# A change to a kernel

A Trainium2 kernel in raw Bass. Each change is traced through the code before it is run; then its result is given, and at the end why.

## The inputs

From the reference program:

~~~python
D_MODEL = 1024
BATCH = 1
SEQ = 512
DEPTH = 2
DEC_BATCH = 1
DEC_SEQ = 32
PAST_LEN = 1024
CHUNK = 64
KEY_BLOCK = 16
N_AB = (DEPTH + 1) // 2
N_C = DEPTH // 2
D_A = D_MODEL
P_A = 64
H_A = D_A // P_A
N_A = 128
G_A = 2
CONV_K = 4
CONV_DIM_A = D_A + 2 * G_A * N_A
H_B = 4
DK_B = D_MODEL // 2 // H_B
DV_B = D_MODEL // H_B
GLA_LOWRANK = 16
GLA_GATE_NORM = 16.0
HGRN_EXPAND = 128
H_C = D_MODEL // HGRN_EXPAND
DK_C = HGRN_EXPAND
DV_C = D_MODEL // H_C
D_C = H_C * DK_C
D_FF = 2816
EPS = 1e-6
TINY = 1e-30
IN_AB = D_A + CONV_DIM_A + H_A + 2 * H_B * DK_B + 2 * H_B * DV_B + GLA_LOWRANK
IN_C = 2 * D_C + 2 * H_C * DV_C
F32 = jnp.float32
kernel_name = 'hybrid_ssd_gla_hgrn2_macaron_stream'
~~~

The reference program's inputs, by name, type and shape:

~~~text
x_prompt: float32 [1, 512, 1024]
x_sample: float32 [1, 32, 1024]
state_ssm: float32 [1, 1, 16, 64, 128]
state_conv: float32 [1, 1, 3, 1536]
state_gla: float32 [1, 1, 4, 128, 256]
state_hgrn: float32 [1, 1, 8, 128, 128]
norm_ffn1: float32 [2, 1024]
ffn1_w_gu: float32 [2, 1024, 5632]
ffn1_w_down: float32 [2, 2816, 1024]
norm_mix: float32 [2, 1024]
ab_w_in: float32 [1, 1024, 5664]
ssm_conv_w: float32 [1, 4, 1536]
ssm_conv_b: float32 [1, 1536]
ssm_dt_bias: float32 [1, 16]
ssm_a_log: float32 [1, 16]
ssm_d: float32 [1, 16]
ssm_norm_w: float32 [1, 1024]
gla_w_gk: float32 [1, 16, 512]
gla_b_gk: float32 [1, 512]
gla_norm_w: float32 [1, 256]
ab_w_out: float32 [1, 2048, 1024]
c_w_in: float32 [1, 1024, 4096]
hgrn_lb_logits: float32 [1, 1024]
hgrn_norm_w: float32 [1, 128]
c_w_out: float32 [1, 1024, 1024]
norm_ffn2: float32 [2, 1024]
ffn2_w_gu: float32 [2, 1024, 5632]
ffn2_w_down: float32 [2, 2816, 1024]
norm_final: float32 [1024]
~~~

## The kernel

This version passes the check below. Parts that the changes do not touch are left out, as marked.

~~~python
from contextlib import ExitStack
import concourse.bass as bass
from concourse import mybir
F = mybir.dt.float32
FR = mybir.dt.float32r
I32 = mybir.dt.int32
ALU = mybir.AluOpType
ACT = mybir.ActivationFunctionType
ds = bass.ds
P = 128
D = 1024
KT = D // P
# ... lines 13 to 18 stand in the diff
FF = 2816
FT = FF // P
GROUPS = [(0, 12), (12, 10)]
# ... lines 22 to 35 left out
OPEN = 5
ORDER = [OPEN] + list(range(OPEN)) + list(range(OPEN + 1, KT))
# ... lines 38 to 43 left out
        for g, (_, nf) in enumerate(GROUPS):
# ... lines 45 to 64 left out
def build(nc, a, o):
    phases, unit_rows = dense_plan()
    plan = {name: (u, n, k) for name, u, n, k in phases}
    with ExitStack() as ctx:
        def sem(name):
            return ctx.enter_context(nc.semaphore(name))
        def at(name, shape, offset, dt=F):
            return nc.alloc_sbuf_tensor_at(name, [P] + list(shape), dt, offset=offset)
        def place(name, shape, where, dt=F):
            off, n = where[0], 4
            for s in shape:
                n *= s
            where[0] += (n + 63) // 64 * 64
            assert where[0] <= nc.sbuf_usable_end, (name, where[0], nc.sbuf_usable_end)
            return at(name, shape, off, dt)
        w = [(nc.sbuf_base + 63) // 64 * 64]
# ... lines 81 to 86 stand in the diff
        whi = [place(f"whi{s}", [12, P], w, FR) for s in range(2)]
        wlo_at = [w[0] + s * 12 * P * 4 for s in range(2)]
        wlo = [place(f"wlo{s}", [12, P], w, FR) for s in range(2)]
        RS = place("RS", [T], w)
        LR = place("LR", [T], w)
        HSS = at("HSS", [D], w[0])
        SQ = place("SQ", [T], w)
        ACC = place("ACC", [T], w)
        assert 2 * T >= D
# ... lines 96 to 103 left out
        free = w[0]
        w = [free]
        xin = place("xin", [NC + 1, D], w)
        rows = place("rows", [3, P], w)
        SSQ = place("SSQ", [NC + 1], w)
        RCOL = place("RCOL", [NC + 1], w)
        DG = place("DG", [NC + 1, P], w)
        SQX = place("SQX", [D], w)
        WIDE = place("WIDE", [5, P], w)
# ... lines 113 to 124 stand in the diff
        keep_ab = w[0]
        yh_at = w[0]
        YH = place("YH", [KT, T], w, FR)
        DTK = at("DTK", [7, NC + 1, HA], yh_at)
        ROWS = at("ROWS", [T], yh_at + T * 4)
# ... lines 130 to 135 stand in the diff
        SZ = place("SZ", [2, T], w)
        XE = [place(f"XE{b}", [TP + 2 * (TS + 3)], w) for b in range(2)]
# ... lines 138 to 141 left out
        HIO = at("HIO", [KT, P], h0_at)
# ... lines 143 to 163 left out
        def scan_memory(tag, start, nv):
# ... lines 165 to 173 left out
            m["rh"], m["rm"] = LR, ACC
            m["si"] = at(tag + "si", [nv * P], raw_at[2] + 8 * P * 4)
# ... lines 176 to 181 left out
            return m
        GM = scan_memory("g_", keep_ab, 2)
        w = [GM["end"]]
        ON = place("ON", [KT, T], w)
# ... lines 186 to 200 stand in the diff
            return x[:, ds(m, 1), :].rearrange("p a t -> p (a t)")
        names = """hi_ready lo_ready unit_done pair_read consts_made vec_psum vec_ready x_psum h_ready
            xh_ready xl_ready sq_ready acc_done ms_ready rs_ready gate_scaled silu_done act_made ah_ready al_ready
# ... lines 204 to 206 left out
            y_weighted yh_ready yl_ready h0_psum h0_landed h0_ready hout_copied hout_stored scan_consts_made st_ready gk_psum pre_act forget_made clamped logs_made q_made g_taken far_placed att_ready last_done last_read b_ready e1_ready
            kd_exp kd_ready gk_read tree_diff tree_exp tree_made turned turned_read level_psum level_placed
            kv_psum s_ready o_psum o_copied o_mean o_rstd o_scaled oh_ready head_out s0_landed sp_stored ss_stored
            g_scaled gs_ready go_made goh_ready gol_ready squares_added gate_weights_clear gate_weights_landed step_exp yt_psum yt_copied x_cleared first_rows rows_late vec_late late_ready rs_col rs_diag rs_psum yf_ready y_col y_rs y_scaled ya_scaled""".split()
        S = {n: sem(n) for n in names}
# ... lines 212 to 223 left out
        def loop(e, lo, hi, body):
            if hi - lo >= 2:
                with engines[e].Fori(lo, hi) as i:
                    body(i)
            elif hi - lo == 1:
                body(lo)
        block = ctx.enter_context(nc.Block())
        @block.sync
        def _(sp):
# ... lines 233 to 298 left out
            def decay_rows(j):
                if j:
                    sp.wait_ge(S["y_psum"], j)
                sp.dma_start(LM[:, :, :, :].rearrange("p e c t -> p e (c t)"),
                             cum_rows[2 * j:2 * j + 2, 0:TP].unsqueeze(0).broadcast_to([P, 2, TP])).then_inc(S["lm_landed"], 16)
# ... lines 304 to 309 left out
            for b in range(2 * KT):
                col = (COL_XBC, COL_Z)[b % 2] + b // 2 * P
                load(u0 + b, (u0 + b) % 4, win[:, :, col:col + P], KT).then_inc(raw_landed[(u0 + b) % 4], 16)
                if b == 1:
# ... lines 314 to 317 left out
                    sp.dma_start(LMS[0:TS, :, :], cum_rows[:, TP:T].unsqueeze(0).broadcast_to([TS, HA, TS])).then_inc(S["lms_landed"], 16)
# ... lines 319 to 331 left out
            for n, (dst, src) in enumerate(((o["ssm_p"], HIO), (o["ssm_s"], HSIO))):
                sp.wait_ge(S["hout_copied"], n + 1)
                for e in range(2):
                    sp.dma_start(dst.rearrange(ssm, e=2)[e * PA:(e + 1) * PA], src[e * PA:(e + 1) * PA, :, :]).then_inc(S["hout_stored"], 16)
# ... lines 336 to 355 left out
            for k, c in enumerate((0, 1, 2, NC)):
                sp.wait_ge(S["y_scaled"], k + 1)
                dst = o["y_p"][0, c * CH:(c + 1) * CH, :] if c < NC else o["y_s"][0]
                sp.dma_start(dst, yout[0:CH if c < NC else TS, c, :]).then_inc(y_stored, 16)
# ... lines 360 to 363 left out
        def _(pool):
# ... lines 365 to 404 left out
            pool.wait_ge(S["unit_done"], plan["ab_heads"][0] + CREDIT)
# ... lines 406 to 410 left out
        def _(act):
# ... lines 412 to 414 left out
            def hi(ps, i, k):
# ... lines 416 to 419 left out
                A(whi[ps % 2][:, 0:k, :], raw[ps % 4][:, 0:k, :], ACT.Copy).then_inc(S["hi_ready"], 1)
            def run(name, evac, begun=False):
                u0, n, k = plan[name]
                steps = max(n // 4, 1)
                def body(i, skip=False):
                    for b in range(min(4, n)):
                        if b or not skip:
                            hi(u0 + b + 2, i, k)
                        evac(i, b)
                if begun:
                    body(0, True)
                loop("act", 1 if begun else 0, steps - 1, body)
                i = steps - 1
                for b in range(min(4, n)):
                    ahead = u0 + 4 * i + b + 2
                    if ahead < len(unit_rows):
                        hi(ahead, 0, unit_rows[ahead])
                    evac(i, b)
            def x_high(e, m, turn, final=False):
                hold("act", S["h_ready"], turn + (e * KT + 1))
                if not final:
                    A(tile(XH, m), tile(H, m), ACT.Copy, scale=vec[:, ds(m + NORM_COL[e], 1)]).then_inc(S["xh_ready"], 1)
            def x_square(e, m, turn):
                hold("act", S["acc_done"], turn + (9 * e - 8))
                A(SQ[:, :], tile(H, m), ACT.Square).then_inc(S["sq_ready"], 1)
# ... lines 445 to 447 left out
            def rms(e, name=None):
# ... lines 449 to 457 left out
                A(RS[:, :], LR[:, :], ACT.Exp, scale=-0.5).then_inc(S["rs_ready"], 1)
            hidden = [0]
            def ffn(tag, e, name=None, final=False):
                for g, (f0, nf) in enumerate(GROUPS):
                    base = hidden[0]
                    def up(i, b):
                        if b % 2 == 0:
                            hold("act", S["gate_scaled"], 2 * i + (base + b // 2 + 1))
                            A(TG[:, :], TG[:, :], ACT.Silu).then_inc(S["silu_done"], 1)
                        else:
                            hold("act", S["act_made"], 2 * i + (base + b // 2 + 1))
                            A(tile(AH, 2 * i + b // 2), AV[:, :], ACT.Copy).then_inc(S["ah_ready"], 1)
# ... lines 470 to 480 left out
            def last_outs(name, e):
# ... lines 482 to 498 left out
                A(yout[:, 3, :], yout[:, 3, :], ACT.Copy, scale=YRS[:, 3:4]).then_inc(S["ya_scaled"], 1)
# ... lines 500 to 507 left out
            def first_x(m):
                act.wait_ge(S["h_ready"], m + 1)
                A(XH[:, m, :], H[:, m, :], ACT.Copy, scale=vec[:, V_F1 + m:V_F1 + m + 1]).then_inc(S["xh_ready"], 1)
            def first_w(u):
                act.wait_ge(raw_landed[u], 16)
                A(whi[u][:, 0:KT, :], raw[u][:, 0:KT, :], ACT.Copy).then_inc(S["hi_ready"], 1)
# ... lines 514 to 538 left out
            A(RCOL[:, :], RCOL[:, :], ACT.Exp, scale=-0.5).then_inc(S["rs_col"], 1)
            hi(2, 0, KT)
            act.wait_ge(S["rs_psum"], 1)
            A(RS[:, :], PM[:, 0:2, :].rearrange("p s t -> p (s t)")[:, 0:T], ACT.Copy).then_inc(S["rs_ready"], 1)
# ... lines 543 to 552 left out
            ub, ux, uy = plan["ab_bc"][0], plan["ab_xz"][0], plan["ab_outy0"][0]
# ... lines 554 to 565 left out
            def first_tap(k):
                act.wait_ge(S["row_placed"], k + 1)
                act.drain()
                A(XLAST[:, 0:6 * NXT].rearrange("p (s r c) -> p c s r", s=2, r=3)[:, CONV[k], :, :],
                  XE[k % 2][:, TP:TP + 2 * (TS + 3)].rearrange("p (s r) -> p s r", s=2)[:, :, 0:3], ACT.Copy).then_inc(S["last_rows"], 1)
                A(CV[k % 2][:, :], XE[k % 2][:, 0:T + 3], ACT.Identity, scale=vec[:, V_CW + CONV[k]:V_CW + CONV[k] + 1],
                  bias=vec[:, V_CB + CONV[k]:V_CB + CONV[k] + 1]).then_inc(S["first_tap"], 1)
            def conv_silu(k):
                dst = BC[:, k, :] if k < 4 else XX[:, k % 2, :]
                act.wait_ge(S["conv_ready"], k + 1)
                A(dst[:, 0:TP], CV[k % 2][:, 0:TP], ACT.Silu)
                A(dst[:, TP:T], CV[k % 2][:, TP + 3:T + 3], ACT.Silu).then_inc(S["xc_ready"], 1)
# ... lines 578 to 604 left out
            def decays(j):
                A(LM[:, :, :, :], LM[:, :, :, :], ACT.Exp, scale=-1.0).then_inc(S["lm_exp"], 1)
# ... lines 607 to 627 left out
            def y_rstd(g):
# ... lines 629 to 631 left out
                A(RY[:, :], RY[:, :], ACT.Exp, scale=-0.5).then_inc(S["y_rstd"], 1)
            def y_high(m):
                act.wait_ge(S["y_weighted"], m + 1)
                A(YH[:, m, :], Y[:, m, :], ACT.Copy).then_inc(S["yh_ready"], 1)
# ... lines 636 to 714 left out
            def heads(name, nh, m, g0, scale, t0):
# ... lines 716 to 726 left out
                def store_states(j):
                    dst = lambda which: o[state_name + which][0, 0][j:j + 1, :, :].rearrange("h k v -> k (h v)")
                    act.dma_start(dst("_p"), m["s"][:, NC - 1, :]).then_inc(S["sp_stored"], 16)
                    act.dma_start(dst("_s"), m["s"][:, NC, :]).then_inc(S["ss_stored"], 16)
# ... lines 731 to 762 left out
                def decay(j):
                    act.wait_ge(S["b_ready"], j + g0 + 1)
                    A(e1[:, :], bw[:, :], ACT.Exp, scale=scale).then_inc(S["e1_ready"], 1)
                def end_decay(j):
                    for c in range(NC + 1):
                        t0, t1 = c * CH, (c + 1) * CH if c < NC else T
# ... lines 769 to 771 left out
                def exps(j, lo, up):
                    for n in range(lo, up):
                        act.wait_ge(S["tree_diff"], (LV - 2) * (j + g0) + (n + 1))
                        t = TP if n < 2 else T
                        A(m["xl"][:, n, 0:t], m["xl"][:, n, 0:t], ACT.Exp, scale=scale).then_inc(S["tree_exp"], 1)
# ... lines 777 to 781 left out
                def turned(j):
                    act.wait_ge(S["turned"], (nv + 1) * (j + 1) + t0)
                    for v in range(nv + 1):
                        if v < nv:
                            dst = m["vt"][:, :, v * P:(v + 1) * P]
                            A(dst[:, 0:NC, :], PM[:, 2 * v, :].rearrange("p (c k) -> p c k", c=NC), ACT.Copy)
                            A(dst[:, NC, :], PM[:, 2 * v + 1, 0:P], ACT.Copy)
                        else:
                            A(m["kt"][:, 0:3, :], PM[:, 1, P:4 * P].rearrange("p (c k) -> p c k", c=3), ACT.Copy)
                            rest = PM[:, 3, P:3 * P].rearrange("p (c k) -> p c k", c=2) if gla else PM[:, 2:4, HT:HT + P]
                            A(m["kt"][:, 3:NC + 1, :], rest, ACT.Copy)
                    act.drain().then_inc(S["turned_read"], 1)
                def far(j):
# ... lines 795 to 797 left out
                    for e in range(2):
                        at0 = 64 * e
# ... lines 800 to 818 left out
                def rstd(j):
                    act.wait_ge(S["o_mean"], j + g0 + 1)
                    if not gla and j + 1 < nh:
                        act.wait_ge(S["turned"], (nv + 1) * (j + 2) + t0)
                    A(two(m["rh"][:, :]), PM[:, 0:2, 0:HT] if gla else PM[:, 2:4, 0:HT], ACT.Ln, scale=1.0 / (nv * P), bias=eps[:, 0:1])
                    act.drain()
                    A(m["rh"][:, :], m["rh"][:, :], ACT.Exp, scale=-0.5).then_inc(S["o_rstd"], 1)
                def out_hi(j):
                    if not gla:
                        act.wait_ge(S["o_scaled"], j + 1)
                        A(COH[:, j, :], m["o"][:, 0, :], ACT.Copy).then_inc(S["oh_ready"], 1)
# ... lines 830 to 900 left out
            def gated_hi(m):
                act.wait_ge(S["go_made"], m + 1)
                A(GOH[:, m, :], ON[:, m, :], ACT.Copy).then_inc(S["goh_ready"], 1)
# ... lines 904 to 934 left out
            def last_hgrn():
# ... lines 936 to 954 left out
                def square(turn):
                    act.wait_ge(S["acc_done"], max(turn - 1, 0) + (9 * 5 - 8))
                    A((SQ, CM["e1"])[turn % 2][:, :], H[:, ORDER[turn], :], ACT.Square).then_inc(S["sq_ready"], 1)
# ... lines 958 to 988 left out
        def _(dve):
            TT, STT, TSC = dve.tensor_tensor, dve.scalar_tensor_tensor, dve.tensor_scalar
            def lo(u):
                k = unit_rows[u]
                dve.wait_ge(S["hi_ready"], u + 1)
                TT(wlo[u % 2][:, 0:k, :], raw[u % 4][:, 0:k, :],
                   whi[u % 2][:, 0:k, :].bitcast(F), ALU.subtract).then_inc(S["lo_ready"], 1)
            def lo_ahead(u0, b, i, k, last):
# ... lines 997 to 1003 left out
                TT(wlo[u % 2][:, 0:k, :], raw[u % 4][:, 0:k, :],
                   whi[u % 2][:, 0:k, :].bitcast(F), ALU.subtract).then_inc(S["lo_ready"], 1)
            def run(name, evac):
                u0, n, k = plan[name]
                def body(i, last=False):
                    for b in range(4):
                        hold("dve", S["unit_done"], 4 * i + (u0 + b + 1 + CREDIT))
                        evac(4 * i + b, u0 + b, b)
                        lo_ahead(u0, b, i, k, last)
                loop("dve", 0, n // 4 - 1, body)
                body(n // 4 - 1, True)
# ... lines 1015 to 1021 left out
            def x_low(e, m, turn):
                hold("dve", S["xh_ready"], turn + (e * KT + 1))
                STT(tile(XL, m), tile(H, m), vec[:, ds(m + NORM_COL[e], 1)], tile(XH, m).bitcast(F),
                    ALU.mult, ALU.subtract).then_inc(S["xl_ready"], 1)
            def sum_square(e, turn):
                hold("dve", S["sq_ready"], turn + (e * KT - 7))
                TT(ACC[:, :], ACC[:, :], SQ[:, :], ALU.add)
                dve.drain().then_inc(S["acc_done"], 1)
            def x_out(e, m, final=False):
                if not final:
                    x_low(e, m, m)
                sum_square(e, m)
# ... lines 1034 to 1042 stand in the diff
                        if final:
                            if m >= 2:
                                dve.wait_ge(S["yt_psum"], m - 1)
                            TSC(YF[:, m % 2, :], H[:, m, :], vec[:, V_FIN + m:V_FIN + m + 1], None, ALU.mult).then_inc(S["yf_ready"], 1)
                        x_out(e, m, final)
                return evac
            hidden = [0]
            def ffn(tag, e, final=False, begun=False):
                if not begun:
                    lo(plan[f"{tag}_up0"][0] + 2)
                dve.wait_ge(S["rs_ready"], e)
                for g, (f0, nf) in enumerate(GROUPS):
# ... lines 1055 to 1065 stand in the diff
                            for b in range(2):
                                hold("dve", S["unit_done"], 4 * i + (u0 + 2 * t + b + 1 + CREDIT))
                                up(None, u0 + b, b)
# ... lines 1069 to 1071 left out
                            TT(AV[:, :], TG[:, :], TU[:, :], ALU.mult).then_inc(S["act_made"], 1)
                            dve.drain()
                            hold("dve", S["ah_ready"], 2 * i + (base + t + 1))
                            TT(tile(AL, 2 * i + t), AV[:, :], tile(AH, 2 * i + t).bitcast(F), ALU.subtract).then_inc(S["al_ready"], 1)
# ... lines 1076 to 1091 left out
            dve.sem_inc(S["pair_read"], CREDIT)
# ... lines 1093 to 1126 left out
            dve.memset(XE[0][:, 0:3], 0.0)
            dve.memset(XE[1][:, 0:3], 0.0)
# ... lines 1129 to 1132 left out
            def small(m, ps, b):
                TT(two(DTG[0:64, :]), pair(ps)[0:64], two(RS[0:64, :]), ALU.mult)
                dve.drain().then_inc(S["pair_read"], 1)
                dve.sem_inc(S["dt_in"], 1)
# ... lines 1137 to 1147 stand in the diff
                lo(ps + 2)
            def taps(k):
                e, cv = XE[k % 2], CV[k % 2]
                dve.wait_ge(S["first_tap"], k + 1)
                for n in range(1, 4):
                    col = V_CW + CONV[k] + NXT * n
                    last = STT(cv[:, :], e[:, n:n + T + 3], vec[:, col:col + 1], cv[:, :], ALU.mult, ALU.add)
# ... lines 1155 to 1157 left out
            def gate_row(m):
                ps = ux + 2 * m + 1
                dve.wait_ge(S["unit_done"], ps + 1 + CREDIT)
                TT(two(SZ[:, m % 2, :]), pair(ps), two(RS[:, :]), ALU.mult).then_inc(S["z_scaled"], 1)
                dve.drain().then_inc(S["pair_read"], 1)
# ... lines 1163 to 1170 left out
            def dt_plus():
                dve.wait_ge(S["dt_exp"], 1)
                TSC(U, E_, 1.0, None, ALU.add).then_inc(S["dt_plus"], 1)
# ... lines 1174 to 1279 left out
            def y_low(m):
                dve.wait_ge(S["yh_ready"], m + 1)
                TT(YL[:, m, :], Y[:, m, :], YH[:, m, :].bitcast(F), ALU.subtract).then_inc(S["yl_ready"], 1)
            def part(b):
                dve.wait_ge(S["unit_done"], uy + b + 1 + CREDIT)
# ... lines 1285 to 1363 left out
            def heads(name, nh, m, g0, weights, first, t0):
# ... lines 1365 to 1368 left out
                scale = 1.0 / 16.0
# ... lines 1370 to 1375 left out
                def units(h, b):
                    dve.wait_ge(S["unit_done"], 4 * h + (u0 + b + 1 + CREDIT))
                    if gla:
                        dst = (q_of(h), k_of(h), m["vw"][:, 0, 0:T], m["vw"][:, 1, 0:T])[b]
                        v = b - 2
                    else:
                        dst = (m["qr"][:, :], m["fr"][:, 0, :], m["vw"][:, 0, 0:T], m["gr"][:, :])[b]
                        v = 0 if b == 2 else -1
                    if v >= 0 and h:
                        dve.wait_ge(S["turned"], t0 + (nv + 1) * (h - 1) + v + 1)
# ... lines 1386 to 1389 left out
                    if gla and b == 0:
                        STT(two(dst), pair(u0 + b), float(P) ** -0.5, two(RS[:, :]), ALU.mult, ALU.mult).then_inc(S["st_ready"], 1)
                    else:
                        TT(two(dst), pair(u0 + b), two(RS[:, :]), ALU.mult).then_inc(S["st_ready"], 1)
                    dve.drain().then_inc(S["pair_read"], 1)
# ... lines 1395 to 1452 left out
                def add_squares(j):
                    if gla:
                        dve.wait_ge(S["o_copied"], j + 1)
                        TT(m["sq"][:, 0, :], m["sq"][:, 0, :], m["sq"][:, 1, :], ALU.add).then_inc(S["squares_added"], 1)
# ... lines 1457 to 1480 left out
                def out(j):
                    dve.wait_ge(S["o_rstd"], j + g0 + 1)
                    for v in range(nv):
                        dst = ON[:, 2 * j + v, :] if gla else m["o"][:, v, :]
# ... lines 1485 to 1510 left out
                dve.wait_ge(S["scan_consts_made"], first)
# ... lines 1512 to 1561 left out
            def gate(m):
                dve.wait_ge(S["unit_done"], plan["ab_g"][0] + m + 1 + CREDIT)
                TT(two(GG[:, m % 2, :]), pair(plan["ab_g"][0] + m), two(RS[:, :]), ALU.mult).then_inc(S["g_scaled"], 1)
                dve.drain().then_inc(S["pair_read"], 1)
# ... lines 1566 to 1569 left out
            def gated_lo(m):
                dve.wait_ge(S["goh_ready"], m + 1)
                TT(GOL[:, m, :], ON[:, m, :], GOH[:, m, :].bitcast(F), ALU.subtract).then_inc(S["gol_ready"], 1)
# ... lines 1573 to 1616 left out
            def last_hgrn():
                u0 = plan["c_open"][0]
                def part(m):
                    dve.wait_ge(S["unit_done"], u0 + m + 1 + CREDIT)
                    STT(two(H[:, m, :]), pair(u0 + m), 1.0, two(H[:, m, :]), ALU.mult, ALU.add)
                    dve.drain().then_inc(S["pair_read"], 1)
# ... lines 1623 to 1642 left out
                def whole(m, ps):
                    dve.wait_ge(S["unit_done"], ps + 1 + CREDIT)
                    residual(5, 1.0, False)(m, ps, 0)
                    dve.sem_inc(S["h_ready"], 1)
                def last_row(m):
                    if m < OPEN - 1:
                        dve.wait_ge(S["last_done"], m + 1)
                    else:
                        dve.wait_ge(S["unit_done"], plan["c_last"][0] + 1 + CREDIT)
                    STT(two(H[:, m, :]), PM[:, 2 * (m % 2):2 * (m % 2) + 2, 0:HT], 1.0, two(H[:, m, :]), ALU.mult, ALU.add)
                    dve.drain().then_inc(S["last_read" if m < OPEN - 1 else "pair_read"], 1)
# ... lines 1654 to 1699 left out
            TSC(LB[:, 3, :], LB[:, 2, :], -1.0, 1.0, ALU.mult, ALU.add)
# ... lines 1701 to 1703 left out
            ffn("l1f2", 6, final=True)
            dve.wait_ge(S["y_rs"], 1)
            for c in (0, 1, 2, NC):
                n = CH if c < NC else TS
                TSC(yout[0:n, c, :], yout[0:n, c, :], YRS[0:n, c:c + 1], None, ALU.mult).then_inc(S["y_scaled"], 1)
# ... lines 1709 to 1748 stand in the diff
                def before(p, r):
                    if p < 2:
                        pe.wait_ge((hs, ls)[p], (hbase, lbase)[p] + r + 1)
                return before
            def mean_square(e):
                pe.wait_ge(S["acc_done"], 9 * e)
                for s in range(2):
                    last = mm(PM[:, s, 0:HT], ones[:, :], ACC[:, s * HT:(s + 1) * HT], start=True, stop=True)
                last.then_inc(S["ms_ready"], 1)
            def x_parts(e):
                return parts_of(S["xh_ready"], S["xl_ready"], e * KT, e * KT)
            hidden = [0]
            def turn_out(m):
# ... lines 1762 to 1766 left out
                    pe.transpose(PM[:, b, c * P:(c + 1) * P], YF[:, m % 2, c * CH:(c + 1) * CH], ident[:, :])
                pe.transpose(PM[0:TS, b + 1, 0:P], YF[:, m % 2, TP:T], ident[:, :]).then_inc(S["yt_psum"], 1)
# ... lines 1769 to 1786 stand in the diff
            for n in range(WARM):
                pe.transpose(PD[:, 0, 0:P], ident[:, :], ident[:, :])
            pe.wait_ge(S["first_rows"], 16)
            mm(PD[:, 2, 0:16], rows[0:16, 0, :], ident[0:16, 0:16], start=True, stop=True).then_inc(S["vec_psum"], 1)
            pe.wait_ge(S["x_cleared"], 1)
            def turn_x(m):
# ... lines 1793 to 1801 left out
                mm(PM[:, b + 1, 0:TS], xin[:, NC, m * P:(m + 1) * P], ident[:, 0:TS], start=True, stop=True).then_inc(S["x_psum"], 1)
            def high_rows(u, r):
                if r == 0:
# ... lines 1805 to 1819 stand in the diff
                pe.wait_ge(S["h_ready"], KT)
                pe.wait_ge(S["rs_diag"], 1)
                for c in range(NC):
                    mm(PM[:, 0, c * P:(c + 1) * P], ones[:, :], DG[:, c, :], start=True, stop=True)
                mm(PM[:, 1, 0:TS], ones[0:TS, :], DG[0:TS, NC, 0:TS], start=True, stop=True).then_inc(S["rs_psum"], 1)
# ... lines 1825 to 1846 left out
                high_rows(1, r)
            low_rows(0, 6, KT)
# ... lines 1849 to 1871 stand in the diff
                for m in range(KT):
                    last = pe.transpose(PM[:, m // 4, (m % 4) * P:(m % 4 + 1) * P], H0[:, m, :], ident[:, :])
                last.then_inc(S["h0_psum"], 1)
            def dt_turn():
                pe.wait_ge(S["dt_in"], 1)
                for c in range(NC + 1):
                    t1 = min((c + 1) * CH, T)
                    last = mm(PM[0:t1 - c * CH, 2, c * HA:(c + 1) * HA], DTG[0:HA, c * CH:t1], ident[0:HA, 0:HA], start=True, stop=True)
                last.then_inc(S["dt_turned"], 1)
            def dt_sums():
# ... lines 1882 to 1885 left out
                mm(PM[:, 3, n + NC * HA:2 * n], ones[0:TS, :], dta[0:TS, NC, :], start=True, stop=True).then_inc(S["dct_psum"], 1)
# ... lines 1887 to 1915 left out
            def turn(j):
# ... lines 1917 to 1921 left out
                pe.transpose(PM[0:TS, 3, 0:P], XX[:, j % 2, TP:T], ident[:, :]).then_inc(S["x_turned"], 1)
            def products(j):
# ... lines 1924 to 1926 left out
                mm(PM[:, 3, 0:P], BT[:, NC, j // 4, :], XDE[:, NC, :], start=True, stop=True).then_inc(S["bx_psum"], 1)
            def mean(g):
                pe.wait_ge(S["y_summed"], 3 * g + 3)
                mm(PM[:, 0, :], ones[:, :], SQY[:, 0, 0:TP], start=True, stop=True)
                mm(PM[:, 1, 0:TS], ones[:, :], SQY[:, 0, TP:T], start=True, stop=True).then_inc(S["y_mean"], 1)
# ... lines 1932 to 1999 left out
            pe.transpose(PM[:, 1, P:2 * P], XLAST[:, :], ident[:, :])
            mean(1)
# ... lines 2002 to 2008 stand in the diff
                gla = nv == 2
                vt, kt, att, ac, s, si = (m[x] for x in ("vt", "kt", "att", "ac", "s", "si"))
                def logits(j):
                    if gla:
                        if j:
                            pe.wait_ge(S["gk_read"], j)
                        for e in range(2):
                            last = mm(PM[:, 2 + e, 512 - HT:512], WGK[0:64, j * P:(j + 1) * P], DTG[0:64, e * HT:(e + 1) * HT], start=True, stop=True)
                        last.then_inc(S["gk_psum"], 1)
                def turns(j):
# ... lines 2019 to 2022 left out
                    for v in range(nv):
# ... lines 2024 to 2026 left out
                        pe.transpose(PM[:, 2 * v + 1, 0:P], m["vw"][:, v, TP:TPAD], ident[:, :]).then_inc(S["turned"], 1)
# ... lines 2028 to 2030 left out
                    for c in range(3, NC + 1):
                        dst = PM[:, 3, (c - 2) * P:(c - 1) * P] if gla else PM[:, c - 1, HT:HT + P]
                        last = pe.transpose(dst, m["kd"][:, c * CH:(c + 1) * CH], ident[:, :])
                    last.then_inc(S["turned"], 1)
                def level(j, n):
# ... lines 2036 to 2045 left out
                    else:
                        l = m["xl"][:, n, :] if n < LV - 2 else m["kw"][:, j % 2, :]
                        r = m["xl"][:, n, :] if n < LV - 1 else m["qw"][:, j % 2, :]
                        bank, at0 = 2 + (n - 2) // 3, 160 * ((n - 2) % 3)
# ... lines 2050 to 2077 left out
                def squares(j):
# ... lines 2079 to 2081 left out
                    for e in range(2):
                        last = mm(PM[:, e if gla else 2 + e, 0:HT], ones[:, :], m["sq"][:, 0, e * HT:(e + 1) * HT], start=True, stop=True)
# ... lines 2084 to 2089 left out
                        level(j, n)
                def tree_end(j):
                    for n in range(5, LV):
# ... lines 2093 to 2105 stand in the diff
                    if gla:
                        part(h, 0, 0, KT)
                        if h >= 2:
# ... lines 2109 to 2131 left out
                    outputs(h - 1, h + 1)
                rows(nh, 4, 0, 5)
# ... lines 2134 to 2161 stand in the diff
                    pe.wait_ge(S["lo_ready"], ps + 1 + CREDIT)
                if q >= 2:
                    pe.wait_ge(S["last_read"], q - 1)
                for p, (wt, x) in enumerate(((whi, COH), (whi, COL), (wlo, COH))):
                    for e in range(2):
                        last = mm(PM[:, 2 * (q % 2) + e, 0:HT], wt[ps % 2][:, q, :], x[:, KT - 1, e * HT:(e + 1) * HT],
                                  start=(p == 0), stop=(p == 2))
                last.then_inc(S["last_done" if q < OPEN - 1 else "unit_done"], 1)
# ... lines 2170 to 2179 stand in the diff
            for c in range(NC + 1):
                n = CH if c < NC else TS
                last = mm(PD[0:n, 0, c:c + 1], ACC[:, c * CH:c * CH + n], ones[:, 0:1], start=True, stop=True)
# ... lines 2183 to 2205 left out
~~~

## The check

Each version is built for the chip and then run in the instruction-level simulator with its race detector on. The run must end, and the outputs must be finite and agree with the reference within bounds. A version can fail by a data race, a semaphore race, a deadlock, NaN or inf, wrong values, a read of memory that it has not written, or a refusal by the build. The simulator fills memory that was never written with NaN and refuses most reads of bytes that still belong to an earlier tile.

## Change 1, to the kernel above

~~~diff
--- before.py
+++ after.py
@@ -13,6 +13,10 @@
 TP, TS = 512, 32
 T = TP + TS
 HT = T // 2
+FRONT = 288
+REST = T - FRONT
+def JOINED(name):
+    return "up" in name or "down" in name
 CH = 128
 NC = TP // CH
 TPAD = TP + CH
@@ -81,6 +85,7 @@
         H = place("H", [KT, T], w)
         XH = place("XH", [KT, T], w, FR)
         XL = place("XL", [KT, T], w, FR)
+        XB = at("XB", [2, KT, T], w[0] - 2 * KT * T * 4, FR)
         raw_at = [w[0] + s * 12 * P * 4 for s in range(4)]
         raw = [place(f"raw{s}", [12, P], w) for s in range(4)]
         whi_at = [w[0] + s * 12 * P * 4 for s in range(2)]
@@ -113,12 +118,14 @@
         w = [free]
         AH = place("AH", [12, T], w, FR)
         AL = place("AL", [12, T], w, FR)
+        AB = at("AB", [2, 12, T], free, FR)
         TG = place("TG", [T], w)
         TU = place("TU", [T], w)
         AV = place("AV", [T], w)
         YF = place("YF", [2, T], w)
         yout = place("yout", [NC + 1, D], w)
         YRS = place("YRS", [NC + 1], w)
+        RT = place("RT", [REST], w)
         w = [free]
         DTG = place("DTG", [T], w)
         WGK = place("WGK", [512], w)
@@ -130,6 +137,8 @@
         SQY = at("SQY", [2, T], yh_at + 4 * T * 4)
         yl_at = w[0]
         YL = place("YL", [KT, T], w, FR)
+        YB = at("YB", [2, KT, T], yh_at, FR)
+        assert yl_at == yh_at + KT * T * 4
         Y = at("Y", [KT, T], yl_at)
         BC = place("BC", [4, T], w)
         XX = place("XX", [2, T], w)
@@ -186,15 +195,28 @@
         GG = place("GG", [2, T], w)
         GOH = at("GOH", [KT, T], GM["xl_at"], FR)
         GOL = at("GOL", [KT, T], GM["qw_at"], FR)
+        GOB = at("GOB", [2, KT, T], GM["xl_at"], FR)
+        assert GM["qw_at"] == GM["xl_at"] + KT * T * 4
         CM = scan_memory("c_", free, 1)
         w = [CM["end"]]
+        cob_at = w[0]
         COH = place("COH", [KT, T], w, FR)
         COL = place("COL", [KT, T], w, FR)
+        COB = at("COB", [2, KT, T], cob_at, FR)
         PD = ctx.enter_context(nc.psum_tensor("PD", [P, 4, 512], F))
         PM = ctx.enter_context(nc.psum_tensor("PM", [P, 4, 512], F))
         cum_rows = nc.dram_tensor("cum_rows", (HA, T), F, kind="Internal").ap()
+        PDF = PD[:, :, :].rearrange("p b c -> p (b c)")
+        def line(b):
+            at0 = 1024 * (b % 2) + 512 - FRONT
+            return PDF[:, at0:at0 + T]
+        def rests(b):
+            at0 = 1024 * (b % 2) + 512
+            return PDF[:, at0:at0 + 2 * REST].rearrange("p (s t) -> p s t", s=2)
+        def joined(ps):
+            return any(u <= ps < u + n for name, (u, n, k) in plan.items() if JOINED(name))
         def pair(b):
-            return PD[:, 2 * (b % 2):2 * (b % 2) + 2, 0:HT]
+            return line(b).rearrange("p (s t) -> p s t", s=2)
         def two(x):
             return x.rearrange("p (s t) -> p s t", s=2)
         def tile(x, m):
@@ -1034,9 +1056,19 @@
             def clear_acc():
                 dve.memset(ACC[:, :], 0.0)
                 dve.drain().then_inc(S["acc_done"], 1)
+            def scaled_sum(dst, ps):
+                TT(dst, line(ps), RS[:, :], ALU.mult)
+                TT(RT[:, :], rests(ps)[:, 1, :], RS[:, FRONT:T], ALU.mult)
+                dve.drain().then_inc(S["pair_read"], 1)
+                TT(dst[:, FRONT:T], dst[:, FRONT:T], RT[:, :], ALU.add)
+                return dve.drain()
             def residual(e, scale, with_x, final=False):
                 def evac(m, ps, b):
                     STT(two(tile(H, m)), pair(ps), scale, two(tile(H, m)), ALU.mult, ALU.add)
+                    if joined(ps):
+                        dve.drain()
+                        h = tile(H, m)[:, FRONT:T]
+                        STT(h, rests(ps)[:, 1, :], scale, h, ALU.mult, ALU.add)
                     dve.drain().then_inc(S["pair_read"], 1)
                     if with_x:
                         dve.sem_inc(S["h_ready"], 1)
@@ -1055,11 +1087,9 @@
                     base = hidden[0]
                     def up(u, ps, b):
                         if b == 0:
-                            TT(two(TG[:, :]), pair(ps), two(RS[:, :]), ALU.mult).then_inc(S["gate_scaled"], 1)
-                            dve.drain().then_inc(S["pair_read"], 1)
+                            scaled_sum(TG[:, :], ps).then_inc(S["gate_scaled"], 1)
                             return
-                        TT(two(TU[:, :]), pair(ps), two(RS[:, :]), ALU.mult)
-                        dve.drain().then_inc(S["pair_read"], 1)
+                        scaled_sum(TU[:, :], ps)
                     u0, n, k = plan[f"{tag}_up{g}"]
                     def body(i, last=False, skip=False):
                         for t in range(2):
@@ -1137,11 +1167,10 @@
             run_low("ab_small", small, 1)
             ub, ux, uy = plan["ab_bc"][0], plan["ab_xz"][0], plan["ab_outy0"][0]
             def row(k, ps):
-                e, s0, s1 = XE[k % 2], PD[:, 2 * (ps % 2), :], PD[:, 2 * (ps % 2) + 1, :]
+                e, out = XE[k % 2], line(ps)
                 dve.wait_ge(S["unit_done"], ps + 1 + CREDIT)
-                TT(e[:, 3:3 + HT], s0[:, 0:HT], RS[:, 0:HT], ALU.mult)
-                TT(e[:, 3 + HT:3 + TP], s1[:, 0:TP - HT], RS[:, HT:TP], ALU.mult)
-                TT(e[:, TP + 6:T + 6], s1[:, TP - HT:HT], RS[:, TP:T], ALU.mult)
+                TT(e[:, 3:3 + TP], out[:, 0:TP], RS[:, 0:TP], ALU.mult)
+                TT(e[:, TP + 6:T + 6], out[:, TP:T], RS[:, TP:T], ALU.mult)
                 dve.tensor_copy(e[:, TP + 3:TP + 6], cst[:, :].rearrange("p (r c) -> p c r", r=3)[:, CONV[k], :])
                 dve.drain().then_inc(S["pair_read"], 1)
                 dve.sem_inc(S["row_placed"], 1)
@@ -1709,40 +1738,51 @@
         @block.tensor
         def _(pe):
             mm = pe.matmul
-            def unit(ps, i, k, rh, rl, before=None, order=None):
+            def row_products(ps, r, x, first, final, before=None):
+                out = line(ps)
+                front, rest = out[:, 0:FRONT], out[:, FRONT:T]
+                hi, lo = whi[ps % 2][:, r, :], wlo[ps % 2][:, r, :]
+                if before:
+                    before(0)
+                mm(front, hi, x[:, 0, r, 0:FRONT], start=first, stop=False)
+                if joined(ps):
+                    if before:
+                        before(1)
+                    mm(rests(ps), hi, x[:, :, r, FRONT:T], start=first, stop=False)
+                else:
+                    mm(rest, hi, x[:, 0, r, FRONT:T], start=first, stop=False)
+                    if before:
+                        before(1)
+                    mm(rest, hi, x[:, 1, r, FRONT:T], start=False, stop=False)
+                mm(front, hi, x[:, 1, r, 0:FRONT], start=False, stop=False)
+                mm(front, lo, x[:, 0, r, 0:FRONT], start=False, stop=final)
+                return mm(rest, lo, x[:, 0, r, FRONT:T], start=False, stop=final)
+            def unit(ps, i, k, x, before=None, order=None):
                 hold("pe", S["lo_ready"], 2 * i + (ps + 1 + CREDIT))
                 hold("pe", S["pair_read"], 2 * i + (ps - 1 + CREDIT))
                 for q, r in enumerate(order or range(k)):
-                    for p, (wt, x) in enumerate(((whi, rh), (whi, rl), (wlo, rh))):
-                        if before:
-                            before(p, q)
-                        for s in range(2):
-                            last = mm(PD[:, 2 * (ps % 2) + s, 0:HT], wt[ps % 2][:, r, :], x[:, r, s * HT:(s + 1) * HT],
-                                      start=(p == 0 and q == 0), stop=(p == 2 and q == k - 1))
+                    last = row_products(ps, r, x, q == 0, q == k - 1, before and (lambda p: before(p, q)))
                 last.then_inc(S["unit_done"], 1)
-            def run(name, rh, rl, before=None, after_first=None, order=None):
+            def run(name, x, before=None, after_first=None, order=None):
                 u0, n, k = plan[name]
-                unit(u0, 0, k, rh, rl, before, order)
+                unit(u0, 0, k, x, before, order)
                 if after_first:
-                    unit_rows(u0 + 1, 0, 3, k, rh, rl)
+                    unit_rows(u0 + 1, 0, 3, k, x)
                     after_first()
-                    unit_rows(u0 + 1, 3, k, k, rh, rl)
-                    run_rest(name, rh, rl)
+                    unit_rows(u0 + 1, 3, k, k, x)
+                    run_rest(name, x)
                 elif n > 1:
-                    unit(u0 + 1, 0, k, rh, rl)
-                    run_rest(name, rh, rl)
-            def run_rest(name, rh, rl):
+                    unit(u0 + 1, 0, k, x)
+                    run_rest(name, x)
+            def run_rest(name, x):
                 u0, n, k = plan[name]
-                loop("pe", 1, n // 2, lambda i: (unit(u0, i, k, rh, rl), unit(u0 + 1, i, k, rh, rl)))
-            def unit_rows(ps, r0, r1, k, rh, rl):
+                loop("pe", 1, n // 2, lambda i: (unit(u0, i, k, x), unit(u0 + 1, i, k, x)))
+            def unit_rows(ps, r0, r1, k, x):
                 if r0 == 0:
                     pe.wait_ge(S["lo_ready"], ps + 1 + CREDIT)
                     pe.wait_ge(S["pair_read"], ps - 1 + CREDIT)
                 for r in range(r0, r1):
-                    for p, (wt, x) in enumerate(((whi, rh), (whi, rl), (wlo, rh))):
-                        for s in range(2):
-                            last = mm(PD[:, 2 * (ps % 2) + s, 0:HT], wt[ps % 2][:, r, :], x[:, r, s * HT:(s + 1) * HT],
-                                      start=(p == 0 and r == 0), stop=(p == 2 and r == k - 1))
+                    last = row_products(ps, r, x, r == 0, r == k - 1)
                 if r1 == k:
                     last.then_inc(S["unit_done"], 1)
             def parts_of(hs, ls, hbase, lbase):
@@ -1769,18 +1809,18 @@
             def ffn(tag, e, start=0, final=False):
                 for g, (_, nf) in list(enumerate(GROUPS))[start:]:
                     if g == 0:
-                        run(f"{tag}_up{g}", XH, XL, x_parts(e), lambda: mean_square(e), ORDER if tag == "l1f2" else None)
+                        run(f"{tag}_up{g}", XB, x_parts(e), lambda: mean_square(e), ORDER if tag == "l1f2" else None)
                     else:
-                        run(f"{tag}_up{g}", XH, XL)
+                        run(f"{tag}_up{g}", XB)
                     before = parts_of(S["ah_ready"], S["al_ready"], hidden[0], hidden[0])
                     if g and final:
                         u0 = plan[f"{tag}_down{g}"][0]
                         for m in range(KT):
-                            unit(u0 + m, 0, nf, AH, AL, None if m else before)
+                            unit(u0 + m, 0, nf, AB, None if m else before)
                             if m:
                                 turn_out(m - 1)
                     else:
-                        run(f"{tag}_down{g}", AH, AL, before)
+                        run(f"{tag}_down{g}", AB, before)
                     hidden[0] += nf
             pe.sem_inc(S["unit_done"], CREDIT)
             pe.wait_ge(S["consts_made"], 2)
@@ -1805,15 +1845,15 @@
                     pe.wait_ge(S["hi_ready"], u + 1)
                 pe.wait_ge(S["xh_ready"], r + 1)
                 pe.wait_ge(S["xl_ready"], r + 1)
-                for p, x in enumerate((XH, XL)):
-                    for s in range(2):
-                        mm(PD[:, 2 * u + s, 0:HT], whi[u][:, r, :], x[:, r, s * HT:(s + 1) * HT], start=(p == 0 and r == 0), stop=False)
+                mm(line(u)[:, 0:FRONT], whi[u][:, r, :], XH[:, r, 0:FRONT], start=r == 0, stop=False)
+                mm(rests(u), whi[u][:, r, :], XB[:, :, r, FRONT:T], start=r == 0, stop=False)
+                mm(line(u)[:, 0:FRONT], whi[u][:, r, :], XL[:, r, 0:FRONT], start=False, stop=False)
             def low_rows(u, r0, r1):
                 if r0 == 0:
                     pe.wait_ge(S["lo_ready"], u + 1 + CREDIT)
                 for r in range(r0, r1):
-                    for s in range(2):
-                        last = mm(PD[:, 2 * u + s, 0:HT], wlo[u][:, r, :], XH[:, r, s * HT:(s + 1) * HT], start=False, stop=(r == KT - 1))
+                    for t0, t1 in ((0, FRONT), (FRONT, T)):
+                        last = mm(line(u)[:, t0:t1], wlo[u][:, r, :], XH[:, r, t0:t1], start=False, stop=(r == KT - 1))
                 if r1 == KT:
                     last.then_inc(S["unit_done"], 1)
             def rms_columns():
@@ -1849,23 +1889,23 @@
             rms_columns()
             low_rows(1, 0, KT)
             late_rows()
-            run_rest("l0f1_up0", XH, XL)
-            run("l0f1_down0", AH, AL, parts_of(S["ah_ready"], S["al_ready"], 0, 0))
+            run_rest("l0f1_up0", XB)
+            run("l0f1_down0", AB, parts_of(S["ah_ready"], S["al_ready"], 0, 0))
             hidden[0] += GROUPS[0][1]
             ffn("l0f1", 0, 1)
-            run("ab_small", XH, XL, x_parts(1))
+            run("ab_small", XB, x_parts(1))
             mean_square(1)
             ub, ux, uy = plan["ab_bc"][0], plan["ab_xz"][0], plan["ab_outy0"][0]
             def bc_rows(k, r0, r1):
-                unit_rows(ub + k, r0, r1, KT, XH, XL)
+                unit_rows(ub + k, r0, r1, KT, XB)
             def x_rows(m, r0, r1):
-                unit_rows(ux + 2 * m, r0, r1, KT, XH, XL)
+                unit_rows(ux + 2 * m, r0, r1, KT, XB)
             def z_rows(m, r0, r1):
-                unit_rows(ux + 2 * m + 1, r0, r1, KT, XH, XL)
+                unit_rows(ux + 2 * m + 1, r0, r1, KT, XB)
             def out_rows(b, r0, r1, first=False):
                 if first:
                     pe.wait_ge(S["yl_ready"], r1)
-                unit_rows(uy + b, r0, r1, 4, YH, YL)
+                unit_rows(uy + b, r0, r1, 4, YB)
             def first_states():
                 pe.wait_ge(S["rows_copied"], 1)
                 pe.wait_ge(S["h0_landed"], 32)
@@ -2002,7 +2042,7 @@
             out_rows(6, 0, 4)
             state_turn(1)
             out_rows(7, 0, 4)
-            run("ab_outy1", YH[:, 4:KT, :], YL[:, 4:KT, :], parts_of(S["yh_ready"], S["yl_ready"], 4, 4))
+            run("ab_outy1", YB[:, :, 4:KT, :], parts_of(S["yh_ready"], S["yl_ready"], 4, 4))
             def heads(name, nh, m, g0, t0, rows, before=None, after_first=None):
                 u0 = plan[name][0]
                 nv = m["nv"]
@@ -2093,13 +2133,13 @@
                         level(j, n)
                     products(j)
                 def own(h, b, r0, r1):
-                    unit_rows(u0 + 4 * h + b, r0, r1, KT, XH, XL)
-                unit(u0, 0, KT, XH, XL, before)
+                    unit_rows(u0 + 4 * h + b, r0, r1, KT, XB)
+                unit(u0, 0, KT, XB, before)
                 if after_first:
                     after_first()
                 logits(0)
                 for b in range(1, 4):
-                    unit(u0 + b, 0, KT, XH, XL)
+                    unit(u0 + b, 0, KT, XB)
                 logits(1)
                 for h in range(1, nh + 1):
                     part = own if h < nh else rows
@@ -2134,28 +2174,28 @@
                 squares(nh - 1)
                 rows(nh, 4, 5, KT)
             def gate_rows(h, b, r0, r1):
-                unit_rows(plan["ab_g"][0] + b, r0, r1, KT, XH, XL)
+                unit_rows(plan["ab_g"][0] + b, r0, r1, KT, XB)
             def open_rows(h, b, r0, r1):
                 r1 = min(r1, KT - 1)
                 if r0 < r1:
                     if r0 < KT - 2:
                         split = min(r1, KT - 2)
-                        unit_rows(plan["c_open"][0] + b, r0, split, KT - 1, COH, COL)
+                        unit_rows(plan["c_open"][0] + b, r0, split, KT - 1, COB)
                         r0 = split
                     if r0 < r1:
                         pe.wait_ge(S["head_out"], 4 + KT)
-                        unit_rows(plan["c_open"][0] + b, r0, r1, KT - 1, COH, COL)
+                        unit_rows(plan["c_open"][0] + b, r0, r1, KT - 1, COB)
             heads("ab_heads", 4, GM, 0, 0, gate_rows, None, lambda: (pe.wait_ge(S["hout_copied"], 2), pe.wait_ge(S["gate_weights_landed"], 16)))
             for b in range(5, KT):
                 gate_rows(4, b, 0, KT)
-            run("ab_outo", GOH, GOL, parts_of(S["goh_ready"], S["gol_ready"], 0, 0))
+            run("ab_outo", GOB, parts_of(S["goh_ready"], S["gol_ready"], 0, 0))
             ffn("l0f2", 2)
             ffn("l1f1", 3)
             heads("c_heads", 8, CM, 4, 12, open_rows, x_parts(4), lambda: mean_square(4))
             ps = plan["c_first"][0]
-            unit_rows(ps, 0, KT - 1, KT, COH, COL)
+            unit_rows(ps, 0, KT - 1, KT, COB)
             pe.wait_ge(S["head_out"], 4 + KT + 1)
-            unit_rows(ps, KT - 1, KT, KT, COH, COL)
+            unit_rows(ps, KT - 1, KT, KT, COB)
             def last_row(q):
                 ps = plan["c_last"][0]
                 if q == 0:
@@ -2170,10 +2210,10 @@
             for q in range(OPEN - 1):
                 last_row(q)
             ps = plan["c_rest"][0]
-            unit_rows(ps, 0, 2, KT, COH, COL)
+            unit_rows(ps, 0, 2, KT, COB)
             last_row(OPEN - 1)
-            unit_rows(ps, 2, KT, KT, COH, COL)
-            unit_rows(ps + 1, 0, KT, KT, COH, COL)
+            unit_rows(ps, 2, KT, KT, COB)
+            unit_rows(ps + 1, 0, KT, KT, COB)
             ffn("l1f2", 5, 0, True)
             turn_out(KT - 1)
             pe.wait_ge(S["acc_done"], 9 * 6)
~~~

### Trace

1. The hunks, in order.
 - Constants: FRONT=288, REST=544-288=256, and `JOINED(name)`, true for names holding "up" or "down".
 - `XB`, `AB`, `YB`, `GOB`, `COB`: joint views over XH/XL, AH/AL, YH/YL, GOH/GOL, COH/COL. `RT` is a new [256] fp32 tile after YRS.
 - `line`, `rests`, `joined`, and a new `pair`: PD columns move.
 - DVE: `scaled_sum`, an extra STT in `residual`, a new `up`, and two TTs instead of three in `row`.
 - PE: `row_products`; `unit`, `run`, `unit_rows` and their callers take one joint operand, and `high_rows` and `low_rows` use the new columns.

2. PSUM geometry. For even b, `line` starts at 512-288=224 and ends at 768. Front is 224..512 in PD bank 0, and rest is 512..768 in bank 1. `rests` is 512..1024, exactly bank 1, as two slots of 256. For odd b everything is 1024 higher: 1248..1536, 1536..1792 and 1536..2048, in banks 2 and 3. Does any matmul output cross a bank? Front has 288 columns ending at a boundary, rest has 256 and rests has 512, which is one bank. None crosses. `low_rows` splits at FRONT too.

3. Accumulation flags. The Trainium skill's PSUM page says that a first matmul clears the bits of its whole bank in the quadrants written. Front and rest lie in different banks, so two starts per unit do not clear each other.
 - Row 0, joined: `mm(front, hi, x[:, 0, ...], start=first)`, then `mm(rests(ps), hi, x[:, :, r, FRONT:T], start=first)`, which fills all 512 columns. The later front and slot-0 matmuls add.
 - Middle row, such as r=4: every start is False, and front, slot 0 and slot 1 all add.
 - Last row: front and slot 0 get `stop=final`; slot 1 never gets stop. Is that harmful? The same page states that last_mm behaves like flag 0, so the data stand.
 - Not joined: rest starts once on hi·xh, then adds hi·xl and lo·xh.
 Columns 0..224 of the front bank are not written, and neither `line` nor `pair` reads them.

4. Arithmetic. Joined front receives hi·xh + hi·xl + lo·xh. Slot 0 receives hi·xh + lo·xh, and slot 1 receives hi·xl. So every joined consumer must add slot 1. The `_up` consumers use `scaled_sum` in both branches. The `_down` consumers use `residual`, which adds `rests(ps)[:, 1, :]` when `joined(ps)`. Slot 0's products are already in `line`, so nothing is counted twice. The visible non-joined names (ab_small, ab_bc, ab_xz, ab_outy0, ab_outy1, ab_heads, ab_g, ab_outo, c_heads, c_open, c_first, c_last, c_rest) contain neither "up" nor "down". Except for c_last, whose products `last_row` puts in PM, their rest is complete in slot 0.

5. Does `joined(ps)` see a static unit on both engines? In `unit`, i goes into the holds separately and ps is `u0`, `u0 + 1`, `u0 + m` or `u0 + b`. In DVE `run`, the call is `evac(4 * i + b, u0 + b, b)`. In `ffn` it is `up(None, u0 + b, b)`, with the 2t step dropped, which keeps parity. All are Python integers inside the phase range.

6. Opening units 0 and 1. `high_rows` waits for `xh_ready` and `xl_ready` r+1, then writes front with XH, rests with XB, and front with XL. `low_rows` adds lo·xh to front and slot 0. The result matches step 4. `vec_psum` used PD bank 2, columns 0:16. The row waits on `xh_ready`, which comes from ACT scaling by `vec`, so the copy out of that bank precedes unit 1's writes. Some text around `late_rows` is left out.

7. Views. XH and XL are 8*544*4=17408 bytes each, a multiple of 64 (272*64), so padding is nil and `w[0] - 2*KT*T*4` is XH's start. AH is 12*544*4=26112=408*64 bytes, so AL is AB's half 1. COH and COL follow in the same way. YH and YL are covered by `yl_at == yh_at + KT * T * 4`, which follows from YH's size. GOB rests on `GM["qw_at"] == GM["xl_at"] + KT*T*4`; the scan layout lines are left out, so that sum cannot be formed.

8. Moving operand legality. `x[:, :, r, 288:544]` is [128, 2, 256]: dim 0 is partitions and the later dims step inside one partition's row of the joint tensor. It holds 512 moving columns, the limit on the TensorE page. The dtype is FR on both sides. `YB[:, :, 4:KT, :]` keeps four dims and r runs 0..3.

9. Waits before reads. Joined `rests` reads XL or AL earlier than before. The code calls `before(0)`, then front, then `before(1)`, then rests. `parts_of` at p=1 waits for `ls` at lbase+r+1, so the low half has landed. Could this deadlock? XL depends on XH and H, and AL on AH and AV; neither needs this unit's later matmuls. Under ORDER, q is still passed as the count. `out_rows` waits on yl_ready, which follows yh_ready.

10. `scaled_sum`, first trip. The first TT writes dst[0:544] from `line` and RS, with one PSUM input. The second writes RT from slot 1 and RS. The drain posts pair_read once, then dst[288:544] += RT, then a second drain. For TG that drain posts gate_scaled, so Silu sees the complete tile. For TU the second drain precedes AV. The in-place read after write sits behind a drain. RT's next write is behind the second drain. PE rewrites the pair only after pair_read, with both PSUM reads finished; counts remain one per unit.

11. `residual`. The first STT updates all of H, a drain follows, the second STT reads H[288:544] and slot 1, and another drain posts pair_read. h_ready comes after it. Final's YF reads H after that drain too.

12. `row`. e[3:515] comes from out[0:512], and e[518:550] from out[512:544]: 32 columns each side. The RS ranges match. `line` crosses a bank in one VectorE read; the errata page says that trn2 can read several PSUM banks with one instruction. PE then works on the other parity's banks.

13. RT's bytes. RT begins at free + 52224 + 6528 + 4352 + 20480 + 64 = free + 83648 and is 1024 long. It is written in every feed-forward, while YF and yout were used only in the last. Does a load ahead or a pending store of another phase hold those bytes? The addresses of H0 and the scan states, and the waits on their stores, are left out. No printed line shows an overlap. The size is guarded by the assertion in `place`. RT's own write precedes its read.

14. Other PD users: the warm-up transposes and the closing `PD[0:n, 0, c:c + 1]` after acc_done 9*6 keep their banks. `small`, `gate`, `units` and `part(m)` go through `pair`, which moved with the writes.

15. Weighing. No printed line yields a fault. The riskiest new access is the read of slot 1 of `rests`, closed by the start over the whole bank, unit_done before it and pair_read after both reads. What remains is RT's placement against unseen lifetimes, which would be a race, and the GOB assertion. The forecast is that the version passes.

Verdict before the run: it passes the check (chance of passing: 75 in 100).

### Result

The version read memory that it had not written, or went out of bounds.

~~~text
RuntimeError: Attempt to read data for sbuf tensor XB_52 (id: 9) accessed memory that's potentially conflicting with
  - XH_50 (line 76, 
~~~

## Trying a fix

The message refuses a read through XB_52 (id 9) because its bytes conflict with XH_50; line 76 is the allocation call inside `at`, and the text is cut after it. ACT writes `XH[:, m, :]` and DVE writes XL, each its own allocated tensor. The added `XB = at("XB", ...)` is a third tensor over their bytes that nothing writes. The first read through it is likely `mm(rests(u), ..., XB[:, :, r, FRONT:T], ...)` in `high_rows`. Step 7 checked that the addresses agree, not which tensor the bytes belong to. AB, YB, GOB and COB repeat the slip. A repair must let writers and readers share one tensor. Writing through a joint tensor, with both halves as slices of it, does so without giving up the 512-column product.

~~~diff
--- before.py
+++ after.py
@@ -84,7 +84,6 @@
         w = [(nc.sbuf_base + 63) // 64 * 64]
         H = place("H", [KT, T], w)
-        XH = place("XH", [KT, T], w, FR)
-        XL = place("XL", [KT, T], w, FR)
-        XB = at("XB", [2, KT, T], w[0] - 2 * KT * T * 4, FR)
+        XB = place("XB", [2, KT, T], w, FR)
+        XH, XL = XB[:, 0, :, :], XB[:, 1, :, :]
         raw_at = [w[0] + s * 12 * P * 4 for s in range(4)]
         raw = [place(f"raw{s}", [12, P], w) for s in range(4)]
@@ -117,7 +116,6 @@
         WIDE = place("WIDE", [5, P], w)
         w = [free]
-        AH = place("AH", [12, T], w, FR)
-        AL = place("AL", [12, T], w, FR)
-        AB = at("AB", [2, 12, T], free, FR)
+        AB = place("AB", [2, 12, T], w, FR)
+        AH, AL = AB[:, 0, :, :], AB[:, 1, :, :]
         TG = place("TG", [T], w)
         TU = place("TU", [T], w)
@@ -132,12 +130,10 @@
         keep_ab = w[0]
         yh_at = w[0]
-        YH = place("YH", [KT, T], w, FR)
+        YB = place("YB", [2, KT, T], w, FR)
+        YH, YL = YB[:, 0, :, :], YB[:, 1, :, :]
         DTK = at("DTK", [7, NC + 1, HA], yh_at)
         ROWS = at("ROWS", [T], yh_at + T * 4)
         SQY = at("SQY", [2, T], yh_at + 4 * T * 4)
-        yl_at = w[0]
-        YL = place("YL", [KT, T], w, FR)
-        YB = at("YB", [2, KT, T], yh_at, FR)
-        assert yl_at == yh_at + KT * T * 4
+        yl_at = yh_at + KT * T * 4
         Y = at("Y", [KT, T], yl_at)
         BC = place("BC", [4, T], w)
@@ -194,14 +190,11 @@
         ON = place("ON", [KT, T], w)
         GG = place("GG", [2, T], w)
-        GOH = at("GOH", [KT, T], GM["xl_at"], FR)
-        GOL = at("GOL", [KT, T], GM["qw_at"], FR)
         GOB = at("GOB", [2, KT, T], GM["xl_at"], FR)
+        GOH, GOL = GOB[:, 0, :, :], GOB[:, 1, :, :]
         assert GM["qw_at"] == GM["xl_at"] + KT * T * 4
         CM = scan_memory("c_", free, 1)
         w = [CM["end"]]
-        cob_at = w[0]
-        COH = place("COH", [KT, T], w, FR)
-        COL = place("COL", [KT, T], w, FR)
-        COB = at("COB", [2, KT, T], cob_at, FR)
+        COB = place("COB", [2, KT, T], w, FR)
+        COH, COL = COB[:, 0, :, :], COB[:, 1, :, :]
         PD = ctx.enter_context(nc.psum_tensor("PD", [P, 4, 512], F))
         PM = ctx.enter_context(nc.psum_tensor("PM", [P, 4, 512], F))
~~~

Every half is now a slice of the tensor that the joint products read, so the bytes belong to the reader's tensor. Each half is a multiple of 64 bytes, so all addresses and space totals stay. The new risk is that XH and its kin become access patterns: `tile` slices them again with a loop register, and left-out lines may need a tensor. Slot 1, which never gets stop, and RT's placement were hidden until now. A pass is more likely than not. Chance of passing: 72 in 100.

The patched version passed the check.

The run confirms that slices of one tensor satisfy the check, that `tile` accepts them, and that slot 1 without `stop` and `RT`'s placement bring no refusal here. No run tested the five mends singly, so that `AB`, `YB`, `GOB` and `COB` would be refused too is inferred from the rule. The patched version was not run on a chip. The patch only quiets the check: addresses, instructions and waits stay. Nothing of the change is given up except the `yl_at` assertion, now true by construction. Which read came first stays a guess.

## Why change 1 failed

The deciding rule stands in the check's text: the simulator "refuses most reads of bytes that still belong to an earlier tile". Before the change, PE took its moving operands through `rh` and `rl`, the same tensors that ACT and DVE had written, so the rule was met. On the printed lines only the checker objects to the joint names: the address is the same, and the semaphores order write before read.

The trace in hindsight. Step 7 went wrong. It computed that "`w[0] - 2*KT*T*4` is XH's start" and treated equal addresses as enough. The waits that step 9 quotes hold, but they do not settle through which tensor the bytes may be read. Setting `first_x` beside `high_rows`, and asking of each which tensor it names, shows the refusal before any run.

Step 15 is false where it says that no printed line yields a fault. It put the riskiest access at VectorE's read of slot 1 of `rests` in PSUM, while the moving operand of the matmul that fills that slot was the fault. Step 13 asked about ownership only for `RT`.

The geometry of step 2 (224, 512, 768) recounts correctly, and the patched version keeps those lines.

To carry over. When a change lays one tensor over others, check that every read goes through the tensor that last wrote those bytes, or a slice of it; for most reads a matching address and a met semaphore do not satisfy this simulator.
